# A change to a kernel

A Trainium2 kernel in raw Bass. Each change is traced through the code before it is run; then its result is given, and at the end why.

## The inputs

From the reference program:

~~~python
D_MODEL = 1024
BATCH = 1
SEQ = 512
DEPTH = 2
N_MIXERS = 2
CHUNK = 128
GMLP_WIDTH = D_MODEL
GMLP_GROUPS = 8
GMLP_GROUP_DIM = GMLP_WIDTH // GMLP_GROUPS
RWKV_HEAD = 64
RWKV_HEADS = D_MODEL // RWKV_HEAD
DECAY_LORA = 64
AAA_LORA = 64
MV_LORA = 32
GATE_LORA = 160
D_FF = 4 * D_MODEL
N_A = (DEPTH + 1) // 2
N_B = DEPTH // 2
N_VRES = max(N_B - 1, 0)
ALPHA = (2.0 * DEPTH) ** 0.25
BETA = (8.0 * DEPTH) ** -0.25
LN_EPS = 1e-5
GN_EPS = 64e-5
kernel_name = 'hybrid_gmlp_rwkv7_deepnorm_trunk'
~~~

The reference program's inputs, by name, type and shape:

~~~text
x: float32 [1, 512, 1024]
ln1_g: float32 [2, 1024]
ln1_b: float32 [2, 1024]
ln2_g: float32 [2, 1024]
ln2_b: float32 [2, 1024]
ffn_w1: float32 [2, 1024, 4096]
ffn_w2: float32 [2, 4096, 1024]
gm_w_in: float32 [1, 1024, 2048]
gm_vn_g: float32 [1, 1024]
gm_vn_b: float32 [1, 1024]
gm_ws: float32 [1, 8, 128, 128]
gm_bs: float32 [1, 8, 128]
gm_w_out: float32 [1, 1024, 1024]
rw_mu: float32 [1, 6, 1024]
rw_w_rkv: float32 [1, 3, 1024, 1024]
rw_w0: float32 [1, 1024]
rw_w1: float32 [1, 1024, 64]
rw_w2: float32 [1, 64, 1024]
rw_a0: float32 [1, 1024]
rw_a1: float32 [1, 1024, 64]
rw_a2: float32 [1, 64, 1024]
rw_g1: float32 [1, 1024, 160]
rw_g2: float32 [1, 160, 1024]
rw_k_k: float32 [1, 1024]
rw_k_a: float32 [1, 1024]
rw_r_k: float32 [1, 16, 64]
rw_gn_g: float32 [1, 1024]
rw_gn_b: float32 [1, 1024]
rw_w_o: float32 [1, 1024, 1024]
rw_v0: float32 [0, 1024]
rw_v1: float32 [0, 1024, 32]
rw_v2: float32 [0, 32, 1024]
~~~

## The kernel

This version passes the check below. Parts that the changes do not touch are left out, as marked.

~~~python
import math
from contextlib import ExitStack
import concourse.bass as bass
from concourse import mybir
P = 128
SLOTS = 4
LN_EPS = 1e-5
GN_EPS = 64e-5
BASE = 8
LEVELS = (8, 16)
Q = 32
ALU = mybir.AluOpType
# ... lines 13 to 16 left out
class Tally:
    def __init__(self, sem):
        self.sem, self.n = sem, 0
    def inc(self, instruction):
        instruction.then_inc(self.sem, 1)
        self.n += 1
        return self.n
# ... lines 24 to 32 left out
def trunk(nc, x, ln1_g, ln1_b, ln2_g, ln2_b, ffn_w1, ffn_w2, gm_w_in, gm_vn_g, gm_vn_b, gm_ws, gm_bs,
          gm_w_out, rw_mu, rw_w_rkv, rw_w0, rw_w1, rw_w2, rw_a0, rw_a1, rw_a2, rw_g1, rw_g2, rw_k_k,
          rw_k_a, rw_r_k, rw_gn_g, rw_gn_b, rw_w_o, out):
    _, S, D = x.shape
    depth, _, FF = ffn_w1.shape
    GROUPS = gm_ws.shape[1]
    TT, KT, FT = S // P, D // P, FF // P
    ALPHA = (2.0 * depth) ** 0.25
    HALF = D // 2
# ... lines 42 to 44 left out
    PAIRS = HH // 2
# ... lines 46 to 49 left out
    assert (S, D, HALF) == (512, 1024, 512) and GROUPS == KT and HH * N == HALF
    def rows(w, c0=0):
        v = w.rearrange("(k p) n -> k p n", p=P)
        return lambda k: v[k, :, c0:c0 + D]
# ... lines 54 to 56 left out
    stream = [("v", "rows", KT, rows(gm_w_in[0], D)), ("u", "columns", KT, columns(gm_w_in[0][:, 0:D])),
# ... lines 58 to 62 left out
    KIND, COUNT = {s[0]: s[1] for s in stream}, {s[0]: s[2] for s in stream}
    row_products = [s[0] for s in stream if s[1] == "rows"]
    normed = ("gm_out", "down0", "rw_out", "down1")
    SLABS = sum(s[2] for s in stream)
    first_slab, first_act, at, act_at = {}, {}, 0, 0
    for name, kind, count, _ in stream:
        first_slab[name] = at
        at += count
        if kind == "rows":
            first_act[name] = act_at
            act_at += count
    with ExitStack() as ctx:
        here = [(nc.sbuf_base + 31) // 32 * 32]
        def sb(name, shape, dtype=F32, at=None):
            size = 4
            for s in shape[1:]:
                size *= s
            where = here[0] if at is None else at
            if at is None:
                here[0] += (size + 31) // 32 * 32
            place[name] = where
            return nc.alloc_sbuf_tensor_at(name, shape, dtype, offset=where)
        place = {}
        def sem(name):
            return ctx.enter_context(nc.semaphore(name))
        raw = sb("raw", [P, SLOTS, D])
        w_hi = sb("w_hi", [P, SLOTS, D], F32R)
        w_lo = sb("w_lo", [P, SLOTS, D], F32R)
        a_hi = sb("a_hi", [P, SLOTS, S], F32R)
        a_lo = sb("a_lo", [P, SLOTS, S], F32R)
        PAD = 8
        xT = sb("xT", [P, KT, PAD + S])
        x_tok = sb("x_tok", [P, TT, D])
        xT_hi = sb("xT_hi", [P, KT, S], F32R)
        xT_lo = sb("xT_lo", [P, KT, S], F32R)
        big = sb("big", [P, FT, S])
        gains = sb("gains", [P, 2, D])
        ident = sb("ident", [P, P])
        relu = sb("relu", [P, 2, S])
# ... lines 102 to 108 stand in the diff
        ws_in = sb("ws_in", [P, GROUPS, P], at=place["big"] + 49152)
        wsT = sb("wsT", [P, GROUPS, P], at=place["big"] + 53248)
        bs_all = sb("bs_all", [P, GROUPS, P], at=place["big"] + 57344)
        cursor = [0, 0]
        def over(name, shape, dtype=F32):
            size = 4
            for n in shape[1:]:
                size *= n
            where, cursor[0] = cursor[0], cursor[0] + (size + 31) // 32 * 32
            assert cursor[0] <= cursor[1], name
            return sb(name, shape, dtype, at=where)
        cursor[:] = place["big"] + (FT * S - 4 * D) * 4, place["gains"]
        k_k, k_a, r_k = (over(name, [P, D]) for name in ("k_k", "k_a", "r_k"))
        start = over("start", [P, 2, PAIRS, P])
        cursor[:] = place["relu"], place["relu"] + 4 * D
# ... lines 124 to 128 left out
        cursor[:] = place["xT_hi"], place["k_k"]
# ... lines 130 to 135 left out
        wa2 = over("wa2", [P, D])
        wa2_hi = over("wa2_hi", [P, D], F32R)
        lg2 = over("lg2", [P, D])
        lg2_hi = over("lg2_hi", [P, D], F32R)
        lg2b = over("lg2b", [P, D])
        wa2_lo = sb("wa2_lo", [P, D], F32R, at=place["wa2"])
        lg2_lo = sb("lg2_lo", [P, D], F32R, at=place["lg2"])
        assert cursor[0] <= place["big"] and 2 * LORA == P
        W_ROWS, A_ROWS = slice(0, LORA), slice(LORA, P)
        bias_parts = over("bias_parts", [P, D], F32R)
# ... lines 146 to 148 left out
        stage = over("stage", [P, 2, D])
        cursor[:] = place["k_k"], place["gains"]
# ... lines 151 to 156 left out
        bias = over("bias", [P, D])
        low_wa_lo = sb("low_wa_lo", [P, S], F32R, at=place["low_wa"])
        low_g_lo = sb("low_g_lo", [P, S], F32R, at=place["low_g"])
        low_stage = [*(sb(f"low_stage{b}", [P, D], at=place["lw1"] + 4 * D * b) for b in range(3)),
                     *(sb(f"low_stage{3 + b}", [P, D], at=place["lora_mix"] + 4 * D * b) for b in range(3)),
                     stage[:, 0, :], stage[:, 1, :]]
        cursor[:] = place["xT_hi"], place["k_k"]
        early = over("early", [P, 2, 4, HALF])
        late = over("late", [P, 3, 2, HALF])
        SIG, AA, KK, RR = range(4)
        GG, VV = range(2)
        tok_ar = over("tok_ar", [P, 2, HALF])
        tok_bk = over("tok_bk", [P, 3, 2, HALF])
        A_, R_, B_, K_ = range(4)
        turned4 = over("turned4", [P, 2, PAIRS, 4, P])
        p_prev0, p_inv0, p_mid0 = (sb(name, [P, HALF], at=place["turned4"] + (PAIRS * 4 * P + m * HALF) * 4)
                                   for m, name in enumerate(("p_prev0", "p_inv0", "p_mid0")))
        kkn, scratch, k_gain = (over(name, [P, HALF]) for name in ("kkn", "scratch", "k_gain"))
# ... lines 175 to 177 left out
        xs, y_square, us = (over(name, [P, HALF]) for name in ("xs", "y_square", "us"))
        yc = over("yc", [P, 2, HALF])
        cursor[:] = place["raw"] + D * 4, place["x_tok"]
# ... lines 181 to 185 left out
        cursor[0] = place["a_hi"]
        rk = over("rk", [P, HALF])
        p_mid, p_inv, p_prev = (over(name, [P, HALF]) for name in ("p_mid", "p_inv", "p_prev"))
        assert cursor[0] == place["a_lo"]
        k_rest = over("k_rest", [P, D])
        later["spread"] = over("spread", [P, ROW_COLS])
        bonus_v = over("bonus_v", [P, HALF])
        assert cursor[0] <= cursor[1] - TT * D * 4
        cursor[0] = cursor[1] - TT * D * 4
        y_tok = over("y_tok", [P, TT, D])
        cursor[:] = place["y_tok"], place["y_tok"] + TT * D * 4
# ... lines 197 to 201 left out
        level_m = (first_m, later_m)
        yT = sb("yT", [P, KT, S], at=place["tok_ar"])
        spare = sb("spare", [P, 4, D], F32R, at=place["early"])
        spare_kk = sb("spare_kk", [P, D], F32R, at=place["kkn"])
        spare_turned = sb("spare_turned", [P, 2, D], F32R, at=place["turned4"])
        spare_k_k = sb("spare_k_k", [P, D], F32R, at=place["k_k"])
        out_hi = (spare[:, 0, :], spare[:, 2, :], spare_kk[:], spare_turned[:, 0, :])
        out_lo = (spare[:, 1, :], spare[:, 3, :], spare_k_k[:], spare_turned[:, 1, :])
# ... lines 210 to 215 stand in the diff
        gn = sb("gn", [P, 2, D], at=place["gains"])
        mu = sb("mu", [P, 6, KT])
        mu_rows = sb("mu_rows", [6 * KT, P])
        halves = sb("halves", [P, 2])
        select = sb("select", [P, BASE])
        decays = sb("decays", [P, 3, PAIRS, 2])
        passing = sb("passing", [P, PAIRS])
        small = sb("small", [P, 11, HH])
        SQ, NORM, RNORM, YSUM, YVAR, YSTD, YR, BONUS = range(8)
        proj = nc.dram_tensor("proj", (6, TT, P, D), F32, kind="Internal").ap()
        bank = [ctx.enter_context(nc.psum_tensor(f"bank{b}", [P, S], F32)) for b in range(8)]
        raw_in = [sem(f"raw_in{j}") for j in range(SLOTS)]
        w_hi_ready, w_lo_ready, slab_used = sem("w_hi_ready"), sem("w_lo_ready"), sem("slab_used")
        a_hi_ready, a_lo_ready = sem("a_hi_ready"), sem("a_lo_ready")
        a_hi_begun, a_lo_begun = sem("a_hi_begun"), sem("a_lo_begun")
        tile_summed, half_summed, x_half = sem("tile_summed"), sem("half_summed"), sem("x_half")
        bank_read = sem("bank_read")
        squared = sem("squared")
        v_read = sem("v_read")
        x_in = [sem(f"x_in{t}") for t in range(TT)]
# ... lines 236 to 241 stand in the diff
        stored = sem("stored")
        lora_in, rw_in, gn_in = sem("lora_in"), sem("rw_in"), sem("gn_in")
        wa_in, bias_in, wa_split, bias_rounded = sem("wa_in"), sem("bias_in"), sem("wa_split"), sem("bias_rounded")
        wa_summed, low_split, g_projected, g_read = sem("wa_summed"), sem("low_split"), sem("g_projected"), sem("g_read")
        a_projected = sem("a_projected")
        low_out = [sem(f"low_out{b}") for b in range(8)]
        WA_STAGE = ((0, 1), (4, 5), (6, 7), (2, 3))
        G_STAGE = (2, 3, 0, 1)
# ... lines 250 to 294 left out
        def quadrant(m):
            return slice(Q * m, Q * (m + 1))
# ... lines 297 to 302 left out
        def _(sp):
            def load(name, source, i, j, dst=None):
                n0 = first_slab[name]
                if n0 + j >= SLOTS or not isinstance(i, int) or i > 0:
                    sp.wait_ge(w_lo_ready, i * SLOTS + (n0 + j - SLOTS + 1))
                dst = raw[:, j, :] if dst is None else dst
# ... lines 309 to 311 left out
            def load_early(t, half):
                sp.dma_start(early[:, half, :, :],
                             proj[0:4, t, :, half * HALF:(half + 1) * HALF].rearrange("u p n -> p u n")
                             ).then_inc(early_in[half], 16)
            def load_late(step):
                t, half = step // 2, step % 2
                sp.dma_start(late[:, step % 3, :, :],
                             proj[4:6, t, :, half * HALF:(half + 1) * HALF].rearrange("u p n -> p u n")
                             ).then_inc(late_in[step % 3], 16)
            for name, _, count, source in stream:
                if count == KT:
                    for i in range(count // SLOTS):
                        for j in range(SLOTS):
                            if (name, i, j) == ("v", 0, 1):
                                for t in range(TT):
                                    sp.dma_start(x_tok[:, t, :], x[0, t * P:(t + 1) * P, :]).then_inc(x_in[t], 16)
# ... lines 328 to 355 left out
                        if (name, i) == ("v", 0):
# ... lines 357 to 360 left out
                            for half, vector in enumerate((gm_vn_g, gm_vn_b)):
                                sp.dma_start(gains[:, half, :], vector.partition_broadcast(P).rearrange("p a n -> p (a n)")
                                             ).then_inc(gains_in, 16)
                        if (name, i) == ("key", 0):
                            sp.wait_ge(slab_used, first_slab["key"])
                            for half, vector in ((W_ROWS, rw_w0), (A_ROWS, rw_a0)):
                                sp.dma_start(bias[half, :], vector.partition_broadcast(LORA).rearrange("p a n -> p (a n)")
                                             ).then_inc(bias_in, 16)
                            sp.wait_ge(x_ready, 2 * TT)
                            for g, vector in enumerate((rw_gn_g, rw_gn_b)):
                                sp.dma_start(gn[:, g, :], vector.partition_broadcast(P).rearrange("p a n -> p (a n)")
                                             ).then_inc(gn_in, 16)
                        if (name, i) == ("receptance", 0):
                            sp.wait_ge(slab_used, first_slab["key"] + 1)
# ... lines 375 to 378 left out
                else:
                    for j in range(SLOTS):
                        load(name, source, 0, j)
                    if name == "down0":
                        sp.wait_ge(slab_used, first_slab["down0"])
# ... lines 384 to 390 left out
                        for i in range(1, count // SLOTS):
# ... lines 392 to 399 left out
            for t in range(TT - 1):
                sp.wait_ge(x_ready, 3 * TT + t + 1)
                sp.dma_start(out[0, t * P:(t + 1) * P, :], x_tok[:, t, :]).then_inc(stored, 16)
            for h in range(2):
                if h == 0:
                    sp.wait_ge(x_half, len(normed))
                else:
                    sp.wait_ge(x_ready, 4 * TT)
# ... lines 408 to 411 left out
        def _(pool):
# ... lines 413 to 416 left out
            def low_weights(i, j):
                pool.wait_ge(w_hi_ready, i * SLOTS + (j + 1))
                nc.gpsimd.tensor_tensor(w_lo[:, j, :], raw[:, j, :], w_hi[:, j, :].bitcast(F32),
                                        ALU.subtract).then_inc(w_lo_ready, 1)
# ... lines 421 to 431 left out
            done = Tally(pool_done)
            done.n = 1
            def then(instruction):
                pool.wait_ge(pool_done, done.inc(instruction))
# ... lines 436 to 461 left out
            then(nc.gpsimd.memset(halves[:], 0.0))
            then(nc.gpsimd.memset(halves[0:MID, 0:1], DECAY))
# ... lines 464 to 466 left out
            low_groups(first_slab["key"] // SLOTS, first_slab["rw_out"] // SLOTS)
            pool.wait_ge(gn_in, 32)
            pool.wait_ge(rw_in, 48)
            def level_of(q, level):
# ... lines 471 to 473 left out
                nc.gpsimd.tensor_tensor(level_m[q.later][level][:], diag[q.later][:],
                                        keep_level[level][:].unsqueeze(1).broadcast_to([P, HH, Q]), ALU.mult
# ... lines 476 to 484 left out
            def scale_k(n):
                now, gain = early[:, n.half], k_a[:, n.half * HALF:(n.half + 1) * HALF]
# ... lines 487 to 490 left out
                link(1, nc.gpsimd.tensor_tensor(k_gain[:], now[:, AA, :], gain, ALU.mult))
                if n.i < 2:
                    link(2, nc.gpsimd.tensor_tensor(k_gain[:], k_gain[:], gain, ALU.subtract))
                    pool.wait_ge(kk_scaled, n.nth(1, 1))
                    link(3, nc.gpsimd.tensor_tensor(k_gain[:], k_gain[:], now[:, KK, :], ALU.mult))
                    nc.gpsimd.tensor_tensor(now[:, KK, :], now[:, KK, :], k_gain[:], ALU.add).then_inc(k_ready, 1)
                    return
                pool.wait_ge(zeroed, 1)
                link(2, nc.gpsimd.tensor_tensor(k_gain[:], k_gain[:], k_rest[:, n.half * HALF:(n.half + 1) * HALF],
                                                ALU.add))
                pool.wait_ge(kk_scaled, n.nth(1, 1))
                nc.gpsimd.tensor_tensor(now[:, KK, :], now[:, KK, :], k_gain[:], ALU.mult).then_inc(k_ready, 1)
            def bonus_terms(n):
                half, col = n.half, slice(n.half * HALF, (n.half + 1) * HALF)
# ... lines 505 to 508 left out
                nc.gpsimd.tensor_tensor(rk[:], early[:, half, RR, :], early[:, half, KK, :], ALU.mult
                                        ).then_inc(rk_scaled, 1)
                pool.wait_ge(rk_scaled, n.nth(1, 1))
                nc.gpsimd.tensor_tensor(rk[:], rk[:], r_k[:, col], ALU.mult).then_inc(rk_ready, 1)
                pool.wait_ge(rk_ready, n.nth(1, 1))
            def finish(s):
                half, col, now = s.half, slice(s.half * HALF, (s.half + 1) * HALF), yc[:, s.i % 2, :]
# ... lines 516 to 519 left out
                link(1, nc.gpsimd.tensor_tensor(now, now, gn[:, 0, col], ALU.mult))
                link(2, nc.gpsimd.tensor_tensor(now, now, gn[:, 1, col], ALU.add))
                pool.wait_ge(bonus_scaled, s.nth(1, 1))
                link(3, nc.gpsimd.tensor_tensor(now, now, bonus_v[:], ALU.add))
                pool.wait_ge(late_in[s.i % 3], s.loaded_late())
                nc.gpsimd.tensor_tensor(y_tok[:, s.t, col], now, late[:, s.i % 3, GG, :], ALU.mult
# ... lines 526 to 540 left out
            then(nc.gpsimd.memset(start[:], 0.0))
            pool.wait_ge(tok_ready, 4)
            scale_k(Step(1))
            pool.wait_ge(slab_used, first_slab["rw_out"] - 3)
            bonus_terms(Step(0))
            pool.wait_ge(slab_used, first_slab["rw_out"] - 2)
            then(nc.gpsimd.memset(inverse[:], 0.0))
            nc.gpsimd.tensor_scalar(k_rest[:], k_a[:], -1.0, 1.0, ALU.mult, ALU.add).then_inc(zeroed, 1)
# ... lines 549 to 556 left out
            def low_out(j):
                pool.wait_ge(w_lo_ready, first_slab["rw_out"] + j)
                pool.wait_ge(w_hi_ready, first_slab["rw_out"] + j + 1)
                pool.wait_ge(y_summed, STEPS - 1)
                nc.gpsimd.tensor_tensor(out_lo[j], out_raw[j], out_hi[j].bitcast(F32), ALU.subtract
# ... lines 562 to 564 left out
            pool.wait_ge(w_lo_ready, first_slab["rw_out"] + KT)
            low_groups(first_slab["rw_out"] // SLOTS + 2, SLABS // SLOTS)
        @block.scalar
        def _(act):
            def load_gains(q, g, b):
                act.wait_ge(x_ready if q > 1 else v_ready, max(q - 1, 1) * TT)
                nc.scalar.dma_start(gains[:, 0, :], g.partition_broadcast(P).rearrange("p a n -> p (a n)")
                                    ).then_inc(gains_in, 16)
                nc.scalar.dma_start(gains[:, 1, :], b.partition_broadcast(P).rearrange("p a n -> p (a n)")
                                    ).then_inc(gains_in, 16)
            def round_weights(i, j, n0):
                n0, j = n0 + j // SLOTS * SLOTS, j % SLOTS
                act.wait_ge(raw_in[j], i * 16 + 16 * (n0 // SLOTS + 1))
                if not isinstance(i, int) or n0 + i * SLOTS >= SLOTS:
                    act.wait_ge(slab_used, i * SLOTS + (n0 + j - SLOTS + 1))
                nc.scalar.activation(w_hi[:, j, :], raw[:, j, :], ACT.Copy).then_inc(w_hi_ready, 1)
            AHEAD = 2
            def ahead(i, j, n0):
                if isinstance(i, int) and n0 + i * SLOTS + j + AHEAD >= SLABS:
                    return
                round_weights(i, j + AHEAD, n0)
            def row_product(name, count, source, wait_source=None, begun=0):
                n0 = first_slab[name]
                def left(i, j):
                    if isinstance(i, int) and i * SLOTS + j < begun:
                        return
                    if wait_source is not None:
# ... lines 592 to 598 left out
                if count > 2 * SLOTS:
                    with act.Fori(1, count // SLOTS - 1) as i:
                        group(i)
                i = count // SLOTS - 1
# ... lines 603 to 606 left out
                        ahead(i, 1, n0)
            def next_weights(name, count):
                for j in range(AHEAD, SLOTS):
                    ahead(count // SLOTS - 1, j, first_slab[name])
            def turned(times, t, rounded=False):
                for h in range(2):
                    b = 2 * t + h
                    act.wait_ge(x_turned, times * 2 * TT + b + 1)
                    dst = (xT_hi[:, 4 * h:4 * h + 4, t * P:(t + 1) * P] if rounded
# ... lines 616 to 639 stand in the diff
                turned(0, t)
            act.wait_ge(xT_ready, 2 * TT)
            nc.scalar.activation(a_hi[:, 0, :], xT[:, 0, PAD:], ACT.Copy).then_inc(a_hi_ready, 1)
            round_weights(0, 1, 0)
            row_product("v", KT, lambda k: xT[:, k, PAD:], begun=1)
            for t in range(TT):
                if t < TT - 1:
                    act.wait_ge(tile_summed, t + 1)
                else:
                    next_weights("v", KT)
                    act.wait_ge(slab_used, first_slab["u"])
                for h in range(2):
                    nc.scalar.activation(v_tok[:, t, h * HALF:(h + 1) * HALF], bank[2 * t + h][:], ACT.Gelu
                                         ).then_inc(v_read, 1)
# ... lines 654 to 660 stand in the diff
                        act.wait_ge(gated, 2 * k + 2)
                        nc.scalar.activation(a_hi[:, k, :], gatedT[:, k, :], ACT.Copy).then_inc(a_hi_ready, 1)
                act.wait_ge(slab_used, n0 + f + 1)
                nc.scalar.activation(uT[:, f, :], bank[f % SLOTS][:], ACT.Gelu).then_inc(bank_read, 1)
                if f == 3:
                    for h in range(2):
                        act.wait_ge(wsT_summed, h + 1)
                        nc.scalar.activation(wsT[:, 4 * h:4 * h + 4, :], bank[6 + h][:].rearrange("p (g t) -> p g t", t=P),
                                             ACT.Copy).then_inc(wsT_ready, 1)
# ... lines 670 to 675 left out
            def mlp(layer):
                n0 = first_slab[f"up{layer}"]
                def up_body(i, j, further=True):
                    act.wait_ge(slab_used, i * SLOTS + (n0 + j + 1))
# ... lines 680 to 682 left out
                    if further:
                        round_weights(i, j + SLOTS, n0)
# ... lines 685 to 696 left out
            for j in range(SLOTS):
                round_weights(0, j, first_slab["key"])
            act.wait_ge(bias_in, 32)
            nc.scalar.activation(bias_parts[:], bias[:], ACT.Copy).then_inc(bias_rounded, 1)
# ... lines 701 to 706 left out
            def projected(u, t):
# ... lines 708 to 712 left out
                for h in range(2):
                    nc.scalar.activation(stage[:, z % 2, h * HALF:(h + 1) * HALF], bank[2 * t + h][:], ACT.Copy
# ... lines 715 to 717 left out
            def store_low(which, t, b):
                nc.scalar.dma_start(proj[which, t], low_stage[b][:]).then_inc(low_out[b], 16)
            def drain_wa(t):
# ... lines 721 to 723 left out
                for h in range(2):
                    for side, summed in enumerate((bank_projected, a_projected)):
                        b = WA_STAGE[t][side]
                        act.wait_ge(summed, 2 * t + h + 1)
                        nc.scalar.activation(low_stage[b][:, h * HALF:(h + 1) * HALF], bank[WA_BANK[t] + 2 * side + h][:],
                                             ACT.Sigmoid).then_inc(proj_read, 1)
                for side, which in enumerate((SIG, AA)):
                    act.wait_ge(proj_read, 4 * t + 3 + side)
                    store_low(which, t, WA_STAGE[t][side])
# ... lines 733 to 735 left out
            def square_kk(n):
                act.wait_ge(kk_scaled, n.nth(1, 1))
                nc.scalar.activation(scratch[:], kkn[:], ACT.Square).then_inc(kk_squared, 1)
            def norm_of(n):
                act.wait_ge(ss_ready, n.nth(1, 1))
                nc.scalar.activation(small[:, NORM, :], small[:, SQ, :], ACT.Sqrt).then_inc(norm_ready, 1)
            def decays_of(n):
# ... lines 743 to 752 left out
                nc.scalar.activation(inv[:], bank[cum][:], ACT.Exp, scale=-1.0).then_inc(exp_ready, 1)
# ... lines 754 to 756 left out
            def turned_pairs(n):
                for p in range(PAIRS):
                    act.wait_ge(turned_summed, n.nth(PAIRS, p + 1))
                    nc.scalar.activation(turned4[:, n.half, p].rearrange("p a t -> p (a t)"), bank[gram_banks(n)[p]][:],
# ... lines 761 to 782 left out
            for u, name in enumerate(products):
                n0 = first_slab[name]
# ... lines 785 to 794 left out
                for t in range(TT - 1 if name == "value" else TT):
                    if name == "value" and t == 2:
                        pass
                    elif t < TT - 1:
                        act.wait_ge(tile_summed, row_products.index(name) * (TT - 1) + t + 1)
                    else:
# ... lines 801 to 803 left out
                        act.wait_ge(slab_used, n0 + KT)
                    if name == "value" and t == 2:
# ... lines 806 to 809 left out
                        act.wait_ge(tile_summed, row_products.index(name) * (TT - 1) + t + 1)
# ... lines 811 to 842 left out
            def square_y(s):
                act.wait_ge(yc_ready, s.nth(1, 1))
                nc.scalar.activation(y_square[:], yc[:, s.i % 2, :], ACT.Square).then_inc(yq_ready, 1)
# ... lines 846 to 853 left out
            def scale_bonus(s):
# ... lines 855 to 858 left out
                for h in range(HH):
                    last = nc.scalar.activation(of_head(bonus_v, h), of_head(late[:, s.i % 3, VV, :], h), ACT.Copy,
                                                scale=small[:, BONUS + s.i % 4, h:h + 1])
                last.then_inc(bonus_scaled, 1)
            def pass_state(s, pairs):
# ... lines 864 to 867 left out
                for p in pairs:
                    for e in range(2):
                        own = slice(e * N, (e + 1) * N)
                        last = nc.scalar.activation(start[own, s.half, p, own], bank[ROWS][own, p * N:(p + 1) * N],
                                                    ACT.Copy, scale=passing[own, p:p + 1])
# ... lines 873 to 879 left out
            def std_y(s):
                act.wait_ge(yvar_ready, s.nth(1, 1))
                nc.scalar.activation(small[:, YSTD, :], small[:, YVAR, :], ACT.Sqrt).then_inc(ystd_ready, 1)
# ... lines 883 to 908 left out
            def round_out(j):
                act.wait_ge(raw_in[j], 16 * (first_slab["rw_out"] // SLOTS + 1))
# ... lines 911 to 952 left out
            act.wait_ge(slab_used, first_slab["rw_out"])
# ... lines 954 to 963 left out
            def round_late(j):
                act.wait_ge(raw_in[j], 16 * (first_slab["rw_out"] // SLOTS + 2))
# ... lines 966 to 995 left out
        def _(dve):
            done = Tally(dve_done)
            def then(instruction):
                dve.wait_ge(dve_done, done.inc(instruction))
            then(nc.vector.memset(xT[:, :, 0:PAD], 0.0))
            then(nc.vector.memset(relu[:], 0.0))
            nc.vector.memset(stats[:, 0, :], 0.0).then_inc(squared, 1)
            nc.vector.memset(stats[:, 1, :], 0.0).then_inc(squared, 1)
            def low_of(i, j, m0, source):
                dve.wait_ge(a_hi_ready, i * SLOTS + (m0 + j + 1))
                nc.vector.tensor_tensor(a_lo[:, j, :], source(i * SLOTS + j), a_hi[:, j, :].bitcast(F32),
                                        ALU.subtract).then_inc(a_lo_ready, 1)
            def groups(count, body):
                if count == KT:
                    for i in range(count // SLOTS):
                        for j in range(SLOTS):
                            body(i, j)
                else:
# ... lines 1014 to 1060 stand in the diff
            def low_x(t, times):
                for h in range(2):
                    k = slice(4 * h, 4 * h + 4)
                    dve.wait_ge(xT_ready, times * 2 * TT + 2 * t + h + 1)
                    nc.vector.tensor_tensor(xT_lo[:, k, t * P:(t + 1) * P],
                                            bank[2 * t + h][:].rearrange("p (k t) -> p k t", t=P),
                                            xT_hi[:, k, t * P:(t + 1) * P].bitcast(F32), ALU.subtract
                                            ).then_inc(xT_split, 1)
            def split_x(t, times):
                dve.wait_ge(xT_ready, times * 2 * TT + 2 * (t + 1))
                here = slice(t * P, (t + 1) * P)
                src = xT[:, :, PAD + t * P:PAD + (t + 1) * P]
                then(nc.vector.tensor_copy(xT_hi[:, :, here], src))
                for h in range(2):
                    k = slice(4 * h, 4 * h + 4)
                    nc.vector.tensor_tensor(xT_lo[:, k, here], src[:, k, :], xT_hi[:, k, here].bitcast(F32),
                                            ALU.subtract).then_inc(xT_split, 1)
# ... lines 1078 to 1083 stand in the diff
                normalise(v_tok[:, t, :], t, v_ready)
            dve.wait_ge(bs_arrived, 16)
            def low_gated(k):
                low_of(k // SLOTS, k % SLOTS, first_act["gm_out"], lambda k: gatedT[:, k, :])
            for g in range(GROUPS):
                dve.wait_ge(mixed, g + 1)
                chunk = gatedT[:, g, :].rearrange("p (c t) -> p c t", t=P)
                dve.wait_ge(bank_read, g + 1)
                nc.vector.tensor_tensor(chunk, bank[4 + g % 4][:].rearrange("p (c t) -> p c t", t=P),
                                        bs_all[:, g:g + 1, :].broadcast_to([P, TT, P]), ALU.add
                                        ).then_inc(gated, 1)
                dve.wait_ge(gated, 2 * g + 1)
                nc.vector.tensor_tensor(gatedT[:, g, :], gatedT[:, g, :], uT[:, g, :], ALU.mult
# ... lines 1097 to 1102 left out
            def mlp(layer, up_before):
                def square(i, j):
                    dve.wait_ge(bank_read, i * SLOTS + (up_before + j + 1))
                    nc.vector.tensor_tensor(big[:, i * SLOTS + j, :], relu[:, j % 2, :], relu[:, j % 2, :],
                                            ALU.mult).then_inc(squared, 1)
# ... lines 1108 to 1133 left out
            def split_low_weights(j):
# ... lines 1135 to 1137 left out
                else:
                    dve.wait_ge(wa_split, j)
                    nc.vector.tensor_tensor(lo[:], raw2[:], hi[:].bitcast(F32), ALU.subtract).then_inc(wa_split, 1)
# ... lines 1141 to 1144 left out
            def mix_into(dst, k, m):
                return nc.vector.scalar_tensor_tensor(dst, xxT[:, k, :], mu[:, m, k:k + 1], xT[:, k, PAD:],
                                                      ALU.mult, ALU.add)
            for k in range(KT):
                dve.wait_ge(xT_ready, 3 * 2 * TT - (1 if k < KT // 2 else 0))
                then(nc.vector.tensor_tensor(xxT[:, k, :], xT[:, k, PAD - 1:PAD - 1 + S], xT[:, k, PAD:],
                                             ALU.subtract))
                if k >= 2:
                    dve.wait_ge(lora_used, k - 1)
                for m, which in enumerate((W_MIX, A_MIX, G_MIX)):
                    mix_into(lora_mix[:, k % 2, m, :], k, which).then_inc(lora_mixed, 1)
            nc.vector.memset(share[:].bitcast(F32), 1.0 / Q).then_inc(ones_ready, 1)
            dve.wait_ge(bias_rounded, 1)
            for m in (1, 3):
                nc.vector.tensor_tensor(bias_parts[quadrant(m), :], bias[quadrant(m), :],
                                        bias_parts[quadrant(m), :].bitcast(F32), ALU.subtract).then_inc(ones_ready, 1)
# ... lines 1161 to 1163 left out
            nc.vector.tensor_tensor(low_wa_lo[A_ROWS, :], bank[5][A_ROWS, :], low_wa_hi[A_ROWS, :].bitcast(F32),
                                    ALU.subtract).then_inc(low_split, 1)
            dve.wait_ge(low_ready, 2)
            nc.vector.tensor_tensor(low_wa_lo[W_ROWS, :], low_wa[W_ROWS, :], low_wa_hi[W_ROWS, :].bitcast(F32),
                                    ALU.subtract).then_inc(low_split, 1)
# ... lines 1169 to 1171 left out
            nc.vector.tensor_tensor(low_g_lo[:], low_g[:], low_g_hi[:].bitcast(F32), ALU.subtract).then_inc(low_split, 1)
            def drain_g(t):
# ... lines 1174 to 1176 left out
                for h in range(2):
                    dve.wait_ge(g_projected, 2 * t + h + 1)
                    nc.vector.tensor_copy(low_stage[b][:, h * HALF:(h + 1) * HALF], bank[G_BANK[t] + h][:]).then_inc(g_read, 1)
            for u, (name, which) in enumerate((("key", K_MIX), ("receptance", R_MIX), ("value", V_MIX))):
                m0 = first_act[name]
                def mix_slab(k):
                    if u * KT + k >= SLOTS:
                        dve.wait_ge(a_lo_ready, m0 + k - SLOTS + 1)
                    mix_into(mix[:, k % SLOTS, :], k, which).then_inc(x_mixed, 1)
# ... lines 1186 to 1212 left out
            def scale_kk(n):
                dve.wait_ge(early_in[n.half], n.loaded())
                nc.vector.tensor_tensor(kkn[:], early[:, n.half, KK, :], k_k[:, n.half * HALF:(n.half + 1) * HALF],
                                        ALU.mult).then_inc(kk_scaled, 1)
            def sum_kk(n):
                dve.wait_ge(kk_squared, n.nth(1, 1))
                nc.vector.tensor_reduce(small[:, SQ, :], by_head(scratch[:]), AX.X, ALU.add).then_inc(ss_ready, 1)
            def decay_before(n):
# ... lines 1221 to 1223 left out
                nc.vector.scalar_tensor_tensor(exponents(n)[0][:], early[:, n.half, SIG, :], -DECAY, bank[decay_banks(n)[0]][:],
                                               ALU.mult, ALU.add).then_inc(lx_ready, 1)
            def normalise_kk(n):
                dve.wait_ge(norm_ready, n.nth(1, 1))
                prep_link(n, 1, nc.vector.tensor_scalar(small[:, NORM, :], small[:, NORM, :], 1e-12, None, ALU.max))
                prep_link(n, 2, nc.vector.reciprocal(small[:, RNORM, :], small[:, NORM, :]))
                prep_link(n, 3, nc.vector.tensor_tensor(by_head(kkn[:]), by_head(kkn[:]), per_head(RNORM), ALU.mult))
            def scale_b(n):
                prep_link(n, 4, nc.vector.scalar_tensor_tensor(scratch[:], kkn[:], -1.0, early[:, n.half, AA, :],
                                                               ALU.mult, ALU.mult))
            def decay_ab(n):
# ... lines 1235 to 1238 left out
                nc.vector.tensor_tensor(tok_ar[:, A_, :], kkn[:], exponents(n)[0][:], ALU.mult).then_inc(tok_ready, 1)
# ... lines 1240 to 1242 left out
                nc.vector.tensor_tensor(tok_bk[:, n.i % 3, 0, :], scratch[:], exponents(n)[1][:], ALU.mult).then_inc(tok_ready, 1)
            def decay_k(n):
# ... lines 1245 to 1247 left out
                nc.vector.tensor_tensor(tok_bk[:, n.i % 3, 1, :], now[:, KK, :], exponents(n)[1][:], ALU.mult).then_inc(tok_ready, 1)
            def decay_r(n):
                now = early[:, n.half]
                dve.wait_ge(exp_ready, exp_done(n)[2])
                nc.vector.tensor_tensor(tok_ar[:, R_, :], now[:, RR, :], exponents(n)[2][:], ALU.mult).then_inc(tok_ready, 1)
# ... lines 1253 to 1258 left out
            def state_decay(s):
# ... lines 1260 to 1264 left out
                nc.vector.tensor_tensor(passing[:], decays[:, s.i % 3, :, 1], decays[:, (s.i + 2) % 3, :, 0],
                                        ALU.mult).then_inc(passing_ready, 1)
# ... lines 1267 to 1282 left out
            def rstd_y(s):
# ... lines 1284 to 1286 left out
                nc.vector.reciprocal(small[:, YR, :], small[:, YSTD, :]).then_inc(yr_ready, 1)
# ... lines 1288 to 1293 left out
            def mask_grams(n, g, blocks=range(PAIRS)):
                for b in blocks:
# ... lines 1296 to 1298 left out
                    nc.vector.tensor_tensor(gram[:, n.half, h:h + 3:2, 2 * g:2 * g + 2, :],
                                            bank[gram_banks(n, g)[b]][:].rearrange("p (e a t) -> p e a t", e=2, a=2),
                                            keep_before[:].unsqueeze(1).broadcast_to([P, 2, 2, P]),
                                            ALU.mult).then_inc(gram_ready, 1)
            def spread_rows(q):
# ... lines 1304 to 1307 left out
                nc.vector.tensor_tensor(spread[q.later][:].rearrange("p (j h c) -> p j h c", j=FAR, h=HH),
                                        block_n[:, :, 1:].unsqueeze(1).broadcast_to([P, FAR, HH, FAR]),
                                        select[:, 0:FAR].unsqueeze(2).unsqueeze(3).broadcast_to([P, FAR, HH, FAR]),
                                        ALU.mult).then_inc(spread_ready, 1)
# ... lines 1312 to 1334 left out
            def low_part(k, tokens, ready, done):
                hi, lo = (a_hi, a_lo) if k < SLOTS else (late_hi, late_lo)
                dve.wait_ge(*ready)
                nc.vector.tensor_tensor(lo[:, k % SLOTS, tokens], yT[:, k, tokens], hi[:, k % SLOTS, tokens].bitcast(F32),
                                        ALU.subtract).then_inc(done, 1)
# ... lines 1340 to 1343 left out
            def low_slab(j):
                dve.wait_ge(w_hi_ready, first_slab["rw_out"] + j + 1)
# ... lines 1346 to 1444 left out
            nc.vector.tensor_tensor(y_tok[:, TT - 1, col], now, gate_shift[:], ALU.add).then_inc(late_used, 1)
# ... lines 1446 to 1448 left out
            dve.wait_ge(w_lo_ready, first_slab["rw_out"] + SLOTS)
            dve.wait_ge(y_turned[1], 2)
            for j in range(SLOTS):
                dve.wait_ge(w_hi_ready, first_slab["rw_out"] + SLOTS + j + 1)
# ... lines 1453 to 1461 left out
        def _(pe):
# ... lines 1463 to 1479 left out
            def row_product(name, count, turning=None, bank_free=None, split_turns=False,
# ... lines 1481 to 1487 left out
                def group(i, start):
                    for j in range(SLOTS):
# ... lines 1490 to 1494 left out
                        last.then_inc(slab_used, 1)
# ... lines 1496 to 1500 left out
                if order is not None:
                    for t, j in order:
# ... lines 1503 to 1505 left out
                        if t == TT - 1:
                            last.then_inc(slab_used, 1)
                        elif j == SLOTS - 1:
                            last.then_inc(tile_summed, 1)
# ... lines 1510 to 1512 left out
                for t in range(TT):
                    if begun and t == 0:
# ... lines 1515 to 1520 left out
                        last.then_inc(tile_summed, 1)
# ... lines 1522 to 1525 left out
                    if name in normed and t > 0:
                        for h in range(2):
                            for j in range(SLOTS):
                                last = half_tile(j, t, h, j == SLOTS - 1, left)
                                if t == TT - 1 and h == 1:
                                    last.then_inc(slab_used, 1)
                                if turning is not None and t >= 2 and (h, j) == (0, 1):
                                    turn_x(turning, t - 2)
                            if h == 0:
                                last.then_inc(half_summed, 1)
                        if t < TT - 1:
                            last.then_inc(tile_summed, 1)
                        continue
                    for j in range(SLOTS):
# ... lines 1540 to 1542 left out
                        if t == TT - 1:
                            last.then_inc(slab_used, 1)
                    if t < TT - 1:
                        last.then_inc(tile_summed, 1)
# ... lines 1547 to 1549 left out
            def column_slab(i, j, n0, tokens=slice(0, S), used=True):
# ... lines 1551 to 1559 left out
                if used:
                    last.then_inc(slab_used, 1)
            def turn_x(norms, t):
                for h in range(2):
                    if norms is not None and (t, h) == (TT - 1, 0):
                        pe.wait_ge(x_half, norms + 1)
                    elif norms is not None:
                        pe.wait_ge(x_ready, norms * TT + t + 1)
# ... lines 1568 to 1961 left out
            def last_value(j, h):
                last = half_tile(j, TT - 1, h, j == SLOTS - 1)
                if h:
                    last.then_inc(slab_used, 1)
# ... lines 1966 to 2008 left out
            for j in range(SLOTS):
                rows_out(j, TT - 1).then_inc(slab_used, 1)
# ... lines 2011 to 2029 left out
~~~

## The check

Each version is built for the chip and then run in the instruction-level simulator with its race detector on. The run must end, and the outputs must be finite and agree with the reference within bounds. A version can fail by a data race, a semaphore race, a deadlock, NaN or inf, wrong values, a read of memory that it has not written, or a refusal by the build. The simulator fills memory that was never written with NaN and refuses most reads of bytes that still belong to an earlier tile.

## Change 1, to the kernel above

~~~diff
--- before.py
+++ after.py
@@ -102,7 +102,11 @@
         stats = sb("stats", [P, 2, 6])
         mean_var = sb("mean_var", [P, 2])
         std = sb("std", [P, 1])
-        rstd = sb("rstd", [P, 1])
+        y_sums = sb("y_sums", [P, 2, 2])
+        eps = sb("eps", [P, 1])
+        less_mean = sb("less_mean", [P, 1])
+        square_sum = sb("square_sum", [P, 1])
+        rstd = sb("rstd", [P, 2])
         v_tok = sb("v_tok", [P, TT, D], at=place["big"])
         uT = sb("uT", [P, KT, S], at=place["big"] + 16384)
         gatedT = sb("gatedT", [P, KT, S], at=place["big"] + 32768)
@@ -210,6 +214,7 @@
         out_raw = (raw[:, 0, :], k_a[:], r_k[:], raw[:, 3, :])
         late_hi = sb("late_hi", [P, SLOTS, S], F32R, at=place["turned4"] + PAIRS * 4 * P * 4)
         late_lo = sb("late_lo", [P, SLOTS, S], F32R, at=place["y_tok"])
+        junk = sb("junk", [P, D], at=place["turned4"])
         gate_gain = sb("gate_gain", [P, HALF], at=place["terms"])
         gate_shift = sb("gate_shift", [P, HALF], at=place["k_gain"])
         DONE = (TT - 1) * P
@@ -236,6 +241,7 @@
         gains_in, ws_arrived, bs_arrived = sem("gains_in"), sem("ws_arrived"), sem("bs_arrived")
         ident_ready, ws_masked, wsT_summed, wsT_ready = sem("ident_ready"), sem("ws_masked"), sem("wsT_summed"), sem("wsT_ready")
         x_turned, xT_ready, xT_split = sem("x_turned"), sem("xT_ready"), sem("xT_split")
+        mean_ready, squares_summed = sem("mean_ready"), sem("squares_summed")
         var_ready, std_ready, x_ready, v_ready = sem("var_ready"), sem("std_ready"), sem("x_ready"), sem("v_ready")
         mixed, gated = sem("mixed"), sem("gated")
         dve_done, pool_done = sem("dve_done"), sem("pool_done")
@@ -616,24 +622,31 @@
                            else xT[:, 4 * h:4 * h + 4, PAD + t * P:PAD + (t + 1) * P])
                     nc.scalar.activation(dst, bank[b][:].rearrange("p (k t) -> p k t", t=P), ACT.Copy
                                          ).then_inc(xT_ready, 1)
-            def std_of(norm, t):
-                act.wait_ge(var_ready, norm * TT + t + 1)
+            def std_of(count):
+                act.wait_ge(var_ready, count)
                 nc.scalar.activation(std[:], mean_var[:, 1:2], ACT.Sqrt).then_inc(std_ready, 1)
+            def deviation_of(norm, t):
+                count = (norm - 1) * (TT - 1) + t + 1
+                act.wait_ge(mean_ready, count)
+                nc.scalar.activation(junk[:], x_tok[:, t, :], ACT.Square, bias=less_mean[:, 0:1],
+                                     accum_out=square_sum[:]).then_inc(squares_summed, 1)
+                act.wait_ge(squares_summed, count)
+                nc.scalar.activation(std[:], square_sum[:], ACT.Sqrt, bias=eps[:, 0:1], scale=1.0 / D
+                                     ).then_inc(std_ready, 1)
             def finish_norm(name, count, norm, times, rounded=False):
-                last = count // SLOTS - 1
-                for t in range(TT):
-                    if t == 2 and times is not None:
-                        turned(times, 0, rounded)
-                        turned(times, 1, rounded)
-                    if t == TT - 1 and times is not None:
-                        if rounded:
-                            for j in range(SLOTS):
-                                round_weights(last + 1, j, first_slab[name])
-                        else:
-                            turned(times, 2)
-                    std_of(norm, t)
+                deviation_of(norm, 0)
+                deviation_of(norm, 1)
                 if times is not None:
-                    for t in range(2 if rounded else TT - 1, TT):
+                    turned(times, 0, rounded)
+                deviation_of(norm, 2)
+                if times is not None:
+                    turned(times, 1, rounded)
+                if rounded:
+                    for j in range(SLOTS):
+                        round_weights(count // SLOTS, j, first_slab[name])
+                std_of(TT + norm)
+                if times is not None:
+                    for t in range(2, TT):
                         turned(times, t, rounded)
             round_weights(0, 0, 0)
             for t in range(TT):
@@ -654,7 +667,7 @@
             for f in range(KT):
                 n0 = first_slab["u"]
                 if f in (1, 2, 3, 4):
-                    std_of(0, f - 1)
+                    std_of(f)
                 ahead(f // SLOTS, f % SLOTS, n0)
                 if f == KT - 1:
                     for k in range(2):
@@ -1014,47 +1027,71 @@
                     with dve.Fori(0, count // SLOTS) as i:
                         for j in range(SLOTS):
                             body(i, j)
-            def normalise(y, var_before, result, between=None, add=None, by_half=False):
+            def normalise(y, var_before, result):
                 for h in range(2):
-                    if add is not None:
-                        add(h)
                     last = done.inc(nc.vector.bn_stats(stats[:, h, :], y[:, h * HALF:(h + 1) * HALF]))
                 dve.wait_ge(dve_done, last)
                 then(nc.vector.bn_aggr(mean_var[:], stats[:].rearrange("p h s -> p (h s)")))
                 nc.vector.tensor_scalar(mean_var[:, 1:2], mean_var[:, 1:2], LN_EPS, None, ALU.add
                                         ).then_inc(var_ready, 1)
-                if between is not None:
-                    between()
                 dve.wait_ge(std_ready, var_before + 1)
-                then(nc.vector.reciprocal(rstd[:], std[:]))
-                parts = (slice(0, HALF), slice(HALF, D)) if by_half else (slice(0, D),)
-                for n, part in enumerate(parts):
-                    then(nc.vector.scalar_tensor_tensor(y[:, part], y[:, part], mean_var[:, 0:1], gains[:, 0, part],
-                                                        ALU.subtract, ALU.mult))
-                    nc.vector.scalar_tensor_tensor(y[:, part], y[:, part], rstd[:, 0:1], gains[:, 1, part],
-                                                   ALU.mult, ALU.add).then_inc(x_half if n + 1 < len(parts) else result, 1)
+                then(nc.vector.reciprocal(rstd[:, 0:1], std[:]))
+                then(nc.vector.scalar_tensor_tensor(y, y, mean_var[:, 0:1], gains[:, 0, :], ALU.subtract, ALU.mult))
+                nc.vector.scalar_tensor_tensor(y, y, rstd[:, 0:1], gains[:, 1, :], ALU.mult, ALU.add).then_inc(result, 1)
             def residual_norm(name, which, times, split=True):
                 dve.wait_ge(gains_in, 32 * (which + 2))
                 product = row_products.index(name)
-                for t in range(TT):
-                    def add(h):
-                        if h == 0:
-                            if t == 0:
-                                dve.wait_ge(tile_summed, product * (TT - 1) + 1)
-                            else:
-                                dve.wait_ge(half_summed, normed.index(name) * (TT - 1) + t)
-                        elif t < TT - 1:
-                            dve.wait_ge(tile_summed, product * (TT - 1) + t + 1)
+                def add(t, h):
+                    if h == 0:
+                        if t == 0:
+                            dve.wait_ge(tile_summed, product * (TT - 1) + 1)
                         else:
-                            dve.wait_ge(slab_used, first_slab[name] + COUNT[name])
-                        y = x_tok[:, t, h * HALF:(h + 1) * HALF]
-                        then(nc.vector.scalar_tensor_tensor(y, y, ALPHA, bank[2 * t + h][:], ALU.mult, ALU.add))
-                    def low_first():
-                        low_x(0, times)
-                        low_x(1, times)
-                    early_low = t == 2 and times is not None and split
-                    normalise(x_tok[:, t, :], (which + 1) * TT + t, x_ready, low_first if early_low else None,
-                              add, t == TT - 1)
+                            dve.wait_ge(half_summed, normed.index(name) * (TT - 1) + t)
+                    elif t < TT - 1:
+                        dve.wait_ge(tile_summed, product * (TT - 1) + t + 1)
+                    else:
+                        dve.wait_ge(slab_used, first_slab[name] + COUNT[name])
+                    y = x_tok[:, t, h * HALF:(h + 1) * HALF]
+                    return nc.vector.scalar_tensor_tensor(y, y, ALPHA, bank[2 * t + h][:], ALU.mult, ALU.add,
+                                                          accum_out=y_sums[:, t % 2, h:h + 1])
+                def centre(t, part, mean, op):
+                    y = x_tok[:, t, part]
+                    then(nc.vector.scalar_tensor_tensor(y, y, mean, gains[:, 0, part], op, ALU.mult))
+                def scaled(t, part):
+                    y = x_tok[:, t, part]
+                    return nc.vector.scalar_tensor_tensor(y, y, rstd[:, t % 2:t % 2 + 1], gains[:, 1, part], ALU.mult, ALU.add)
+                def reciprocal_of(t):
+                    dve.wait_ge(std_ready, (which + 1) * TT + t + 1)
+                    then(nc.vector.reciprocal(rstd[:, t % 2:t % 2 + 1], std[:]))
+                whole, parts = slice(0, D), (slice(0, HALF), slice(HALF, D))
+                for t in range(TT - 1):
+                    then(add(t, 0))
+                    if t:
+                        reciprocal_of(t - 1)
+                        centre(t - 1, whole, less_mean[:, 0:1], ALU.add)
+                        scaled(t - 1, whole).then_inc(x_ready, 1)
+                    then(add(t, 1))
+                    nc.vector.tensor_scalar(less_mean[:], y_sums[:, t % 2, 0:1], y_sums[:, t % 2, 1:2], -1.0 / D, ALU.add, ALU.mult
+                                            ).then_inc(mean_ready, 1)
+                last = TT - 1
+                if times is not None and split:
+                    low_x(0, times)
+                then(add(last, 0))
+                done.inc(nc.vector.bn_stats(stats[:, 0, :], x_tok[:, last, parts[0]]))
+                if times is not None and split:
+                    low_x(1, times)
+                reciprocal_of(last - 1)
+                centre(last - 1, whole, less_mean[:, 0:1], ALU.add)
+                then(add(last, 1))
+                then(nc.vector.bn_stats(stats[:, 1, :], x_tok[:, last, parts[1]]))
+                then(nc.vector.bn_aggr(mean_var[:], stats[:].rearrange("p h s -> p (h s)")))
+                nc.vector.tensor_scalar(mean_var[:, 1:2], mean_var[:, 1:2], LN_EPS, None, ALU.add
+                                        ).then_inc(var_ready, 1)
+                scaled(last - 1, whole).then_inc(x_ready, 1)
+                reciprocal_of(last)
+                for part, ready in zip(parts, (x_half, x_ready)):
+                    centre(last, part, mean_var[:, 0:1], ALU.subtract)
+                    scaled(last, part).then_inc(ready, 1)
                 if times is not None and split:
                     for t in range(2, TT):
                         low_x(t, times)
@@ -1078,6 +1115,7 @@
             groups(KT, lambda i, j: low_of(i, j, first_act["v"], lambda k: xT[:, k, PAD:]))
             for t in range(TT):
                 split_x(t, 0)
+            then(nc.vector.memset(eps[:], LN_EPS))
             dve.wait_ge(gains_in, 32)
             for t in range(TT):
                 dve.wait_ge(v_read, 2 * t + 2)
~~~

### Trace

1. The hunks in order.
   - Small tiles: adds `y_sums`, `eps`, `less_mean`, `square_sum`; `rstd` becomes [P, 2].
   - `junk` [P, D] at `place["turned4"]`.
   - Semaphores `mean_ready`, `squares_summed`.
   - ACT: `std_of(count)`, new `deviation_of`, reordered `finish_norm`.
   - The gMLP loop calls `std_of(f)`.
   - DVE: plain `normalise`; `residual_norm` pipelined over tiles, with `accum_out` sums; `x_half`, `x_ready`, `var_ready` re-placed.
   - DVE: memset of `eps`.

2. Space. The bases are raw, w_hi, w_lo 49152, a_hi and a_lo 16384, xT 16640, x_tok 16384, xT_hi and xT_lo 32768, big 65536, gains 8192, ident 512, relu 4096: 209664 bytes. Printed small tiles (stats 64, mean_var, std, rstd 96, mu 192, mu_rows 512, halves and select 64, decays 96, passing 32, small 352) add 1408, giving 211072. The four new tiles take 32 bytes each: 211200 against about 208 KiB. `rstd` stays at 32. The starting `sbuf_base` and any permanent tiles on omitted lines are not visible; about 1,600 bytes remain on the printed figures.

3. Where is `junk`? The cursor starts at `xT_hi`: early 16384, late 12288, tok_ar 4096 end at `big`; tok_bk 12288 follows. So `turned4` begins at big+12288 and `junk` covers big+12288..16384. That is `v_tok[:, 3, :]`, `big` slabs 6 and 7, and `spare_turned[:, 0, :]`, which is `out_hi[3]`. `yT` (tok_ar + 16384) ends exactly at big+12288. `late_hi` starts 8192 above `turned4`.

4. Does `junk` destroy live data? Norm 1: `deviation_of` waits `mean_ready`, which follows `tile_summed` of gm_out; the matmuls over `v_tok` precede it, since gm_out consumes `gatedT`, which waited on `mixed`. Norms 2 and 4: slabs 6 and 7 are split into a_hi and a_lo long before the last group, whose first `tile_summed` DVE awaited. Later DVE writes of `big` come after the `std_ready` waits, so the reverse direction is ordered too.

5. Norm 3 is the sharper case: does PE still read `out_hi[3]`? The last printed use is `rows_out(j, TT - 1).then_inc(slab_used, 1)` for the four j; the row product that closes rw_out is on omitted lines after it, and its `tile_summed` comes from `row_product`. The Trainium skill's TensorE page says matmuls start and complete in program order, so on that reading tile 0's sum implies that slab 3's hi part is finished. Pool or DVE reads of it fed that same matmul. The call itself is left out, so this rests on the printed order.

6. Counts. `var_ready`: v gives 4, then one per norm, so `std_of(TT + norm)` waits 5, 6, 7, 8. `mean_ready`: three per norm; norm 1 waits 1, 2, 3, norm 4 waits 10, 11, 12. `std_ready`: 4 from v, then 3+1 per norm; `reciprocal_of` waits (which+1)*4+t+1: 5..8 for which 0, 17..20 for which 3. `x_ready` stays four per norm and `x_half` one, so `x_half` reaches 4 for the output store.

7. Is there a cycle? Trip t=0: DVE adds both halves and raises `mean_ready` 1; ACT runs deviation 0. Trip t=1: add(1,0) needs PE's half 1; reciprocal 0; `x_ready` +1; add(1,1); mean 2. PE at t=2, (h, j)=(0, 1), turns tile 0 needing `x_ready` +1, already given. Trip t=2: add(2,0), `x_ready` +2, mean 3. ACT: deviation 1, turned 0, deviation 2, turned 1. PE at t=3 turns tile 1, needing +2. DVE `low_x(0)` needs turned 0; add(3,0) needs half 3; `low_x(1)` needs turned 1, whose only predecessor is deviation 2 and mean 3. PE's t=3 second half needs none of these ACT instructions beyond that. `round_weights` waits for that half and sits after turned 1. Then `var_ready`, `std_of`, the last reciprocal, and tiles 2 and 3 are turned. Everything advances.

8. Reuse of one-element tiles. `less_mean` t is read by ACT and by `centre(t)`, which is waited on through `then`; the next write follows. DVE's own read after its write passes through `mean_ready` → ACT → `std_ready`, so it is ordered. `std`: the next ACT write waits a `mean_ready` or `var_ready` raised after the `then` on the reciprocal. `square_sum` and `junk`: ACT waits `squares_summed` before the Sqrt, and the next Square waits a mean that followed `std_ready`. `rstd` columns alternate: `scaled(2)` reads column 0 while `reciprocal_of(3)` writes column 1.

9. `stats[:, 0]` is written by an instruction counted but not waited on at once. The later `then` waits a larger `dve_done` total, including that increment, before `bn_aggr`. `scaled(last - 1)` stands after `var_ready`, with its centring already waited on. `eps` is written with `then` long before the first deviation, and ACT meets it behind `mean_ready`.

10. Values. `less_mean` = (s0+s1)·(-1/D); Square with that bias gives (x−mean)²; Sqrt with scale 1/D and bias eps gives the deviation; `centre` uses add for tiles 0..2 and subtract with `mean_var` for tile 3. The sum of outputs is the natural meaning of `accum_out`; the Trainium skill describes the ACT accumulator as adding fp32 results along the free dim. Scalars are [P, 1] pointers or immediates, and each DVE add has just one PSUM input.

11. Banks. Tile t's banks 2t and 2t+1 are read by `add` before `x_ready`, which `turn_x` awaits; `low_x` awaits the matching `xT_ready` count per half. No two engines share a bank unguarded.

12. Weighing: the riskiest new access is `junk` on `out_hi[3]` in norm 3, closed by DVE's `tile_summed` wait and PE's program order. Residual doubts are the hidden space total and accumulator details. The forecast is a pass.

Verdict before the run: it passes the check (chance of passing: 80 in 100).

### Result

The version passed the check. It also gave the right result on a Trainium2 chip.

## Why change 1 passed

A near version failed with a data race:

~~~text
RaceCondition: Single-core race (core 0)
WRITE(y_sums_65) without proper synchronization with prior op READ(y_sums_65) which is DVE instruction #80, but this WRITE is only synchronized with DVE instructions through #79.
Prior Instruction I-2890 : DVE TensorScalarPtr wait:S[dve_done]>=29 out=[dt.float32@less_mean_67_set:[[1, 128], [1, 1]]] in=[dt.float32@y_sums_65_set:[[2, 128], [1, 1]], dt.float32@y_sums_65_set+1:[[2, 128], [1, 1]], -0.0009765625] op0=AluOpType.add reverse0=False op1=AluOpType.mult reverse1=False apply_transpose=False is_tensor_scalar_addr=False is_scalar_tensor_tensor=False is_tensor_tensor_scan=False negate_second_output=False  update:S[mean_ready]++1
[cut]
~~~

From that version to this one (the hunks that bear on the fault; 3 others are left out):

~~~diff
--- before.py
+++ after.py
@@ -103,9 +103,9 @@
         mean_var = sb("mean_var", [P, 2])
         std = sb("std", [P, 1])
-        y_sums = sb("y_sums", [P, 2])
+        y_sums = sb("y_sums", [P, 2, 2])
         eps = sb("eps", [P, 1])
         less_mean = sb("less_mean", [P, 1])
         square_sum = sb("square_sum", [P, 1])
-        rstd = sb("rstd", [P, 1])
+        rstd = sb("rstd", [P, 2])
         v_tok = sb("v_tok", [P, TT, D], at=place["big"])
         uT = sb("uT", [P, KT, S], at=place["big"] + 16384)
@@ -1060,8 +1060,8 @@
                 def scaled(t, part):
                     y = x_tok[:, t, part]
-                    return nc.vector.scalar_tensor_tensor(y, y, rstd[:, 0:1], gains[:, 1, part], ALU.mult, ALU.add)
+                    return nc.vector.scalar_tensor_tensor(y, y, rstd[:, t % 2:t % 2 + 1], gains[:, 1, part], ALU.mult, ALU.add)
                 def reciprocal_of(t):
                     dve.wait_ge(std_ready, (which + 1) * TT + t + 1)
-                    then(nc.vector.reciprocal(rstd[:], std[:]))
+                    then(nc.vector.reciprocal(rstd[:, t % 2:t % 2 + 1], std[:]))
                 whole, parts = slice(0, D), (slice(0, HALF), slice(HALF, D))
                 for t in range(TT - 1):
~~~

The easiest place to break is reuse of the sums tile. Each trip ends with a `tensor_scalar` that reads both of its sums and raises only `mean_ready`, which DVE never awaits. The next DVE access is `then(add(t, 0))` of the following trip, whose `accum_out` writes a sum.

In the near version `y_sums` was [P, 2], and the message shows the `tensor_scalar` reading both of its columns, so any later `accum_out` write falls on a column just read; the near version's `accum_out` line is not printed. Its message shows that clash: the prior read is the `TensorScalarPtr` raising `mean_ready`, DVE #80, and the write is synchronised only through #79. #79 is likely `add(t, 1)` and the write likely the next trip's `add(t, 0)`; the message names neither. The rule, from the message, is that the checker wants a wait or an explicit drain even between two DVE instructions, where the later one writes what the earlier one reads.

Here `accum_out=y_sums[:, t % 2, h:h + 1]` sends that write to the other slot. A slot returns two tiles later. Before then `reciprocal_of(t - 1)` awaits `std_ready`, which ACT raises in `deviation_of` only after `mean_ready`, so the old read is complete.

`rstd[:, t % 2:t % 2 + 1]` does likewise at the tail: `scaled(2)` reads column 0 and `reciprocal_of(3)` writes column 1, because the `var_ready` behind its wait precedes `scaled(2)`. No run shows that rstd clash alone (not run).

The trace in hindsight. The forecast was right, but the trace missed the main risk. Step 8 closes `less_mean`, `std`, `square_sum` and `rstd`; it never tests the overwrite of `y_sums`, the pair the near run failed on. Its `rstd` column check is correct and catches the sibling hazard.

Step 7 is false in "whose only predecessor is deviation 2 and mean 3": turned 1 also awaits `x_turned`, raised by PE's turn of tile 1 in the first half of t=3. The conclusion stands, since that turn's printed wait is `x_ready` +2, given in trip 2. Step 11 is inexact in saying that `turn_x` awaits `x_ready`: for the first half of tile 3 it awaits `x_half`, which DVE raises after both adds of that tile, so the banks are still guarded.

The sums in step 2 and the counts in step 6 recompute. Step 5 rested on left-out lines, and step 10 guessed what `accum_out` sums; the check and the chip run settle these, and the hidden space total, for this version.

To carry over. When a DVE loop is pipelined across tiles, check for each small tile that its last read, if it raises only a semaphore for another engine, is awaited before the next write of the same slot; here two alternating slots plus the `std_ready` wait do it.
